# A change to a kernel

A Trainium2 kernel in Tile. Each change is traced through the code before it is run; then its result is given, and at the end why.

## The inputs

From the reference program:

~~~python
D_MODEL = 1024
BATCH = 1
SEQ = 2048
DEPTH = 1
MIX_WIDTH = D_MODEL
MLSTM_HEADS = 4
MLSTM_WIDTH = MIX_WIDTH // 2
MLSTM_V_DIM = MLSTM_WIDTH // MLSTM_HEADS
MLSTM_QK_DIM = MLSTM_V_DIM // 2
QK_WIDTH = MLSTM_HEADS * MLSTM_QK_DIM
QK_CONV = 4
CHUNK = 64
POOL_WIDTH = MIX_WIDTH - MLSTM_WIDTH
POOL_WINDOWS = (2, 4, 8, 16)
POOL_GROUPS = len(POOL_WINDOWS)
POOL_GROUP_DIM = POOL_WIDTH // POOL_GROUPS
D_FF = 2816
FFN_CONV = 3
EPS = 1e-6
SPLITS = (2 * QK_WIDTH,
          2 * QK_WIDTH + MLSTM_WIDTH,
          2 * QK_WIDTH + 2 * MLSTM_WIDTH,
          2 * QK_WIDTH + 2 * MLSTM_WIDTH + 2 * MLSTM_HEADS)
IN_WIDTH = SPLITS[-1] + POOL_WIDTH
kernel_name = "hymba_mlstm_multiscale_pool_convffn"
_drawn_inputs = setup_inputs
def setup_inputs(seed: int = 0) -> dict:
    key = jax.random.key(seed)
    ks = jax.random.split(key, 16)
    f32 = jnp.float32
    nrm = lambda k, shape, s: (jax.random.normal(k, shape, f32) * s).astype(f32)
    f_bias = jnp.broadcast_to(jnp.linspace(3.0, 6.0, MLSTM_HEADS, dtype=f32), (DEPTH, MLSTM_HEADS))
    b_gates = jnp.concatenate([nrm(ks[3], (DEPTH, MLSTM_HEADS), 0.1),
                               f_bias + nrm(ks[4], (DEPTH, MLSTM_HEADS), 0.1)], axis=-1)
    return {
        "x": nrm(ks[0], (BATCH, SEQ, D_MODEL), 1.0),
        "mix_norm": 1.0 + nrm(ks[1], (DEPTH, D_MODEL), 0.02),
        "w_in": nrm(ks[2], (DEPTH, D_MODEL, IN_WIDTH), D_MODEL ** -0.5),
        "b_gates": b_gates,
        "w_qk_conv": nrm(ks[5], (DEPTH, QK_CONV, 2 * QK_WIDTH), QK_CONV ** -0.5),
        "head_norm": 1.0 + nrm(ks[6], (DEPTH, MLSTM_WIDTH), 0.02),
        "w_pool": nrm(ks[7], (DEPTH, POOL_GROUPS, POOL_GROUP_DIM, POOL_GROUP_DIM), POOL_GROUP_DIM ** -0.5),
        "pool_scale": 1.0 + nrm(ks[8], (DEPTH, POOL_WIDTH), 0.02),
        "w_out": nrm(ks[9], (DEPTH, MIX_WIDTH, D_MODEL), MIX_WIDTH ** -0.5),
        "ffn_norm": 1.0 + nrm(ks[10], (DEPTH, D_MODEL), 0.02),
        "w_up": nrm(ks[11], (DEPTH, D_MODEL, 2 * D_FF), D_MODEL ** -0.5),
        "w_ffn_conv": nrm(ks[12], (DEPTH, FFN_CONV, 2 * D_FF), FFN_CONV ** -0.5),
        "b_ffn_conv": nrm(ks[13], (DEPTH, 2 * D_FF), 0.02),
        "w_down": nrm(ks[14], (DEPTH, D_FF, D_MODEL), D_FF ** -0.5),
        "final_norm": 1.0 + nrm(ks[15], (D_MODEL,), 0.02),
    }
def setup_inputs(seed=0):
    import zlib
    import numpy as np
    out = dict(_drawn_inputs(seed))
    spreads = {}
    factors = {'mix_norm': 3.136,
     'head_norm': 8.0,
     'pool_scale': 5.467,
     'ffn_norm': 4.608,
     'b_ffn_conv': 4.582,
     'final_norm': 2.864}
    for name, (base, spread) in spreads.items():
        noise = np.random.default_rng([zlib.crc32(name.encode()), seed]).standard_normal(out[name].shape)
        drawn = base * np.exp(spread * noise) if base else spread * noise
        out[name] = __import__('jax').numpy.asarray(drawn.astype(out[name].dtype))
    for name, factor in factors.items():
        out[name] = (out[name] * factor).astype(out[name].dtype)
    return out
~~~

## The kernel

This version passes the check below. Parts that the changes do not touch are left out, as marked.

~~~python
from contextlib import ExitStack
import concourse.bass as bass
import concourse.tile as tile
from concourse import mybir
F32 = mybir.dt.float32
F32R = mybir.dt.float32r
BF16 = mybir.dt.bfloat16
AF = mybir.ActivationFunctionType
ALU = mybir.AluOpType
AX = mybir.AxisListType
P = 128
SEQ = 2048
D = 1024
KT = D // P
BT = 512
NB = SEQ // BT
TT = BT // P
H = 4
DK = 64
DV = 128
VA = DV + 2
DFF = 2816
NJ = DFF // P
HT = 1024
HTT = HT // P
WINDOWS = (2, 4, 8, 16)
HALO = 16
EPS = 1e-6
V_MIX = 0
V_FFN = V_MIX + KT
V_HEAD = V_FFN + KT
V_PSC = V_HEAD + 4
V_QKC = V_PSC + 4
V_FC = V_QKC + 16
V_FB = V_FC + 2 * NJ * 3
V_BG = V_FB + 2 * NJ
V_N = V_BG + TT * 8
C_ID = 0
C_TRI = C_ID + P
C_TAB = C_TRI + P
C_N = C_TAB + 4 * HALO
GW = 32
NTMP = 6
NEG = -3.0e38
class Sides:
    def __init__(self):
        self.streams = []
    def add(self, steps, every=1):
        s = [steps, every, 0]
        self.streams.append(s)
        return s
    def tick(self):
        for s in list(self.streams):
            s[2] += 1
            if s[2] >= s[1]:
                s[2] = 0
                if next(s[0], self) is self:
                    self.streams.remove(s)
    def finish(self, *which):
        while any(s in self.streams for s in which or list(self.streams)):
            for s in which or list(self.streams):
                if s in self.streams and next(s[0], self) is self:
                    self.streams.remove(s)
def trunk(tc, x, xT, w_in, w_gate, w_pool, w_out, w_up, w_down, vecs, fin, cst, out):
    nc = tc.nc
    pe, act, dve, pool, sp = nc.tensor, nc.scalar, nc.vector, nc.gpsimd, nc.sync
    def f(ap):
        return ap.bitcast(F32)
    def split_h(h, src, scale=None):
        if scale is None:
            act.copy(out=h, in_=src)
        else:
            act.activation(h, src, AF.Copy, scale=scale)
    def split_l(h, l, src, scale=None):
        if scale is None:
            dve.tensor_tensor(out=l, in0=src, in1=f(h), op=ALU.subtract)
        else:
            dve.scalar_tensor_tensor(out=l, in0=src, scalar=scale, in1=f(h), op0=ALU.mult, op1=ALU.subtract)
    def split(h, l, src, scale=None):
        split_h(h, src, scale)
        split_l(h, l, src, scale)
    def products(o, terms, first=True, last=True):
        n = len(terms)
        for i, ((lh, ll), (rh, rl)) in enumerate(terms):
            pe.matmul(o, lhsT=lh, rhs=rh, start=first and i == 0, stop=False)
            pe.matmul(o, lhsT=lh, rhs=rl, start=False, stop=False)
            pe.matmul(o, lhsT=ll, rhs=rh, start=False, stop=last and i == n - 1)
    def paired_products(outs, terms, first=True):
        for n, (a, b) in enumerate(((0, 0), (0, 1), (1, 0))):
            for o, (l, r) in zip(outs, terms):
                pe.matmul(o, lhsT=l[a], rhs=r[b], start=first and n == 0, stop=n == 2)
    def parts(t, *idx):
        return t[(slice(None), 0) + idx], t[(slice(None), 1) + idx]
    sides = Sides()
    tick = sides.tick
    with ExitStack() as ctx:
        con = ctx.enter_context(tc.tile_pool(name="con", bufs=1, side="left"))
        psum = ctx.enter_context(tc.tile_pool(name="ps", bufs=2, space=bass.MemoryType.PSUM))
        dram = ctx.enter_context(tc.tile_pool(name="scr", bufs=1, space=bass.MemoryType.DRAM))
        sml = ctx.enter_context(tc.tile_pool(name="sml", bufs=2, side="left"))
        ctx.enter_context(tc.manual_schedule())
        def big():
            return psum.tile([P, 512], F32, tag="big", name="big", bufs=4)
        def bank(shape):
            return psum.tile(shape, F32, tag="mm", name="mm", bufs=2)
        def nbank(shape):
            return psum.tile(shape, F32, tag="num", name="num", bufs=2)
        def exp_ln_tables():
            act.preload_act_table_set("natural_log_exp_and_others")
        def wait(n):
            for _ in range(n):
                yield
        def rsqrt(ssq, n, scale, tables=False):
            v = sml.tile([P, n], F32, tag=f"rv{n}", name="rv")
            t = sml.tile([P, n], F32, tag=f"rt{n}", name="rt")
            y = sml.tile([P, n], F32, tag=f"ry{n}", name="ry")
            dve.tensor_scalar(v, ssq, scale, EPS, op0=ALU.mult, op1=ALU.add)
            if tables:
                exp_ln_tables()
            act.activation(t, v, AF.Ln)
            act.activation(y, t, AF.Exp, scale=-0.5)
            yield
            dve.tensor_tensor(out=t, in0=y, in1=y, op=ALU.mult)
            dve.tensor_tensor(out=t, in0=t, in1=v, op=ALU.mult)
            dve.tensor_scalar(t, t, -0.5, 1.5, op0=ALU.mult, op1=ALU.add)
            dve.tensor_tensor(out=y, in0=y, in1=t, op=ALU.mult)
            return y
        vec = con.tile([P, V_N], F32, name="vec")
        ident = con.tile([P, P], F32, name="ident")
        ones = con.tile([P, 1], F32, name="ones")
        ssq2 = con.tile([P, SEQ // P, 2], F32, name="ssq2")
        x2d = [dram.tile([P, D], F32, name=f"x2d{t}") for t in range(SEQ // P)]
        mix = tc.alloc_tile_pool(name="mix", bufs=1, side="left", reuse_waits="tile")
        sm1 = tc.alloc_tile_pool(name="sm1", bufs=2, side="right", reuse_waits="tile")
        ph1 = tc.alloc_tile_pool(name="ph1", bufs=1, side="right", reuse_waits="tile")
        hT = [ph1.tile([P, 2, BT], F32R, name=f"hT{k}") for k in range(KT)]
        mixT = [mix.tile([P, 2, BT], F32R, name=f"mixT{k}") for k in range(KT)]
# ... lines 138 to 144 left out
        def w_load(n):
            if n < len(units):
                raws[n] = mix.tile([P, 2, 512], F32, tag="wraw", name="wraw", bufs=2)
                sp.dma_start(raws[n], units[n])
        def w_split_h(n):
            if n < len(units):
                whl[n] = mix.tile([P, 2, 2, 512], F32R, tag="whl", name="whl", bufs=4)
                split_h(whl[n][:, 0], raws[n])
        def w_split_l(n):
            if n < len(units):
                split_l(whl[n][:, 0], whl[n][:, 1], raws.pop(n))
        used = [0]
        def project(op, evacuate, before=None):
            banks = [None] * 4
            for half in range(2):
# ... lines 160 to 180 left out
        flags = set()
        def until(*flag):
            while flag not in flags:
                yield
        def need(*flag):
            while flag not in flags:
                tick()
        free = {"mm": 2, "num": 2, "prs": 2, "tmp": NTMP, "kws": 1, "qss": 2}
        def take(ring, n=1):
            while free[ring] < n:
                yield
            free[ring] -= n
        def take_now(ring, n=1):
            while free[ring] < n:
                tick()
            free[ring] -= n
        def give(ring, n=1, lag=0):
            def later():
                yield from wait(lag)
                free[ring] += n
            if lag:
                sides.add(later())
            else:
                free[ring] += n
        def tmp():
            return ph1.tile([P, HALO + BT], F32, tag="tmp", name="tmp", bufs=NTMP)
        norm_r, norm_R = {}, {}
        def norm_scale(b):
            sq = sm1.tile([P, TT, 2], F32, tag="nsq", name="nsq")
            for t in range(TT):
                for i in range(2):
# ... lines 212 to 214 left out
                    if b or i:
                        yield from wait(2 if b else 1)
                    junk = ph1.tile([P, 512], BF16, tag="junk", name="junk")
                    act.activation(junk, xt[:, 0:512], AF.Square, accum_out=sq[:, t, i:i + 1])
                    give("tmp")
            ssq = sm1.tile([P, TT], F32, tag="nssq", name="nssq")
            dve.tensor_tensor(out=ssq, in0=sq[:, :, 0], in1=sq[:, :, 1], op=ALU.add)
            r = yield from rsqrt(ssq, TT, 1.0 / D)
            norm_r[b] = sm1.tile([P, TT], F32, tag="nr", name="nr")
            rs = sm1.tile([P, 2, TT], F32, tag="rs", name="rs")
            rh = sm1.tile([P, TT], F32R, tag="rh", name="rh")
# ... lines 226 to 231 left out
            dg = ph1.tile([P, 2, TT, P], F32R, tag="prs", name="prs", bufs=2)
            for i in range(2):
                dve.tensor_tensor(out=dg[:, i], in0=ident.unsqueeze(1).to_broadcast([P, TT, P]), in1=rs[:, i].unsqueeze(2).to_broadcast([P, TT, P]), op=ALU.mult)
            yield from wait(3)
            yield from take("mm")
            rp = bank([P, BT])
# ... lines 238 to 241 left out
            norm_R[b] = ph1.tile([P, BT], F32, tag="R", name="R", bufs=2)
# ... lines 243 to 245 left out
        def x_load(b, k):
            if b < NB and k < KT:
                xts[b, k] = ph1.tile([P, BT], F32, tag="xT", name="xT", bufs=2)
                sp.dma_start(xts[b, k], xT[b, k])
        def x_split(b, ks):
            for k in ks:
                g = vec[:, V_MIX + k:V_MIX + k + 1]
                xk = xts.pop((b, k))
                split_h(hT[k][:, 0], xk, g)
                yield
                split_l(hT[k][:, 0], hT[k][:, 1], xk, g)
                flags.add(("x", b, k))
                x_load(b, k + 2)
                yield
# ... lines 260 to 267 left out
        ones_r = ph1.tile([P, P], F32R, name="ones_r")
# ... lines 269 to 280 left out
        for _ in range(4):
            next(first)
        sides.add(first)
        tri = ph1.tile([P, P], F32R, name="tri")
        tab = ph1.tile([P, 4, HALO], F32, name="tab")
        cr = tmp()
        wgr = tmp()[:, 0:KT * 8].rearrange("p (k c) -> p k c", k=KT)
        wg = ph1.tile([P, KT, GW], F32R, name="wg")
        wpr = tmp()[:, 0:512]
        free["tmp"] -= 3
        wp = ph1.tile([P, 2, 512], F32R, name="wp")
        qk_halo = ph1.tile([P, 4, 3], F32, name="qk_halo")
        u = [ph1.tile([P, HALO + BT], F32, name=f"u{g}") for g in range(4)]
        C = ph1.tile([P, 2, VA], F32, name="C")
        c_now = ph1.tile([P, 2, 2, VA], F32R, tag="chl", name="chl", bufs=3)
        va = [ph1.tile([P, 2, H, VA], F32R, name=f"va{t}") for t in range(TT)]
        m_now = sm1.tile([1, TT + 1, H], F32, tag="mrow", name="mrow")
# ... lines 298 to 320 left out
        def in_op(b, channels):
            def op(w, kp, j, i):
                assert ("x", b, 2 * kp + j) in flags
                a, c = parts(hT[2 * kp + j]), parts(w, j)
                sl = slice(i * P, (i + 1) * P)
                if channels:
                    return (c[0][:, sl], c[1][:, sl]), a
                return (a[0][:, sl], a[1][:, sl]), c
            return op
        state = {}
        def gates(b):
            take_now("mm")
            gp = bank([GW, BT])
            for k in range(KT):
                for i in range(2):
                    pe.matmul(gp, lhsT=wg[:, k], rhs=hT[k][:, i], start=k == 0 and i == 0, stop=k == KT - 1 and i == 1)
            gl = ph1.tile([16, BT], F32, tag="gl", name="gl")
            act.copy(out=gl, in_=gp[0:16])
            give("mm")
            state["gl", b] = gl
            tick()
# ... lines 342 to 359 left out
        def in_phase(b):
            def qk_out(i, o):
# ... lines 362 to 364 left out
                if i == 0:
                    state["qk", b] = ph1.tile([P, 4, BT], F32, tag="qk", name="qk")
# ... lines 367 to 374 left out
            def v_out(t, o):
                if b:
                    need("hs", b - 1)
                split(va[t][:, 0, :, 0:DV], va[t][:, 1, :, 0:DV], o.rearrange("p (h c) -> p h c", h=H), norm_r[b][:, t:t + 1])
                flags.add(("v", b, t))
            def o_out(t, o):
                if b:
                    need("ho", b - 1)
                s = ph1.tile([P, 512], F32, tag=f"so{t}", name=f"so{t}")
                act.activation(s, o, AF.Copy, scale=norm_r[b][:, t:t + 1])
                state["so", b, t] = s
                if t == TT - 1:
                    for s in range(TT):
                        act.activation(state["so", b, s], state["so", b, s], AF.Sigmoid)
                    exp_ln_tables()
                    flags.add(("o", b))
            def u_out(g, o):
                if b:
                    need("pool", b - 1)
                dve.tensor_copy(u[g][:, 0:HALO], u[g][:, BT:BT + HALO])
                dve.tensor_tensor(out=u[g][:, HALO:], in0=o, in1=norm_R[b], op=ALU.mult)
# ... lines 396 to 407 left out
            def before(i):
                if i == 0 and b + 1 < NB:
                    sides.add(x_split(b + 1, range(KT)))
            project(in_op(b, True), u_out, before)
            flags.add(("u", b))
        def chain(b):
            nonlocal m_now
            gl = state.pop(("gl", b))
            yield from wait(3)
            yield from take("mm")
            gp = bank([P, TT, 16])
# ... lines 419 to 421 left out
            gt = sm1.tile([P, TT, 8], F32, tag="gt", name="gt")
# ... lines 423 to 427 left out
            lf = sm1.tile([P, TT, H], F32, tag="lf", name="lf")
            lfs = sm1.tile([P, 2, TT, H], F32R, tag="lfs", name="lfs")
            yield from until("qk", b)
            e = sm1.tile([P, TT, H], F32, tag="lfe", name="lfe")
            act.activation(e, gt[:, :, 4:8], AF.Abs)
            act.activation(e, e, AF.Exp, scale=-1.0)
            act.activation(e, e, AF.Ln, bias=ones)
            yield from wait(2)
            dve.scalar_tensor_tensor(out=lf, in0=gt[:, :, 4:8], scalar=0.0, in1=e, op0=ALU.min, op1=ALU.subtract)
            split_h(lfs[:, 0], lf)
            yield
            split_l(lfs[:, 0], lfs[:, 1], lf)
            yield from wait(3)
            yield from take("mm")
            bp = bank([P, TT * H])
# ... lines 443 to 445 left out
            bs = sm1.tile([P, TT * H], F32, tag="bs", name="bs")
            w = sm1.tile([P, TT * H], F32, tag="w", name="w")
            dve.tensor_copy(bs, bp)
            dve.tensor_tensor(out=w.rearrange("p (t h) -> p t h", t=TT), in0=gt[:, :, 0:4], in1=bs.rearrange("p (t h) -> p t h", t=TT), op=ALU.subtract)
            give("mm")
            yield from wait(2)
            yield from take("mm", 2)
            wt = bank([16, P])
# ... lines 454 to 457 left out
            ml = sm1.tile([16, P], F32, tag="ml", name="ml", bufs=1)
            br = sm1.tile([1, TT, H], F32, tag="br", name="br")
            dve.tensor_tensor_scan(ml, wt, ones[0:16].to_broadcast([16, P]), initial=NEG, op0=ALU.max, op1=ALU.mult)
            dve.tensor_copy(br.rearrange("p t h -> p (t h)"), bl)
            give("mm", 2)
            yield from wait(2)
            yield from take("mm")
            mp = bank([1, TT, H])
            pe.transpose(out=mp.rearrange("p t h -> p (t h)"), in_=ml[:, P - 1:P], identity=ident[0:16, 0:16])
            yield
            mr = sm1.tile([1, TT + 1, H], F32, tag="mrow", name="mrow")
# ... lines 469 to 472 left out
            give("mm")
            yield from wait(2)
            yield from take("mm")
            mc = bank([16, 1])
            pe.matmul(mc, lhsT=mr[:, 0:TT].rearrange("p t h -> p (t h)"), rhs=ones[0:1], start=True, stop=True)
            yield
            m = sm1.tile([16, 1], F32, tag="m", name="m")
            ng = sm1.tile([16, P], F32, tag="ng", name="ng", bufs=1)
            er = sm1.tile([16, P], F32, tag="er", name="er", bufs=1)
            rows = dram.tile([2, 16, P], F32, name=f"rows{b}")
# ... lines 483 to 487 left out
            give("mm")
            yield from wait(2)
            yield from take("mm")
            mt = bank([P, 16])
            pe.transpose(out=mt, in_=ng, identity=ident[0:16, 0:16])
            yield
            em = sm1.tile([P, 16], F32, tag="em", name="em")
# ... lines 495 to 502 left out
            spread(b, 1, rows)
            yield from wait(2)
            for c in range(TT):
                sides.add(chunk(b, c, w))
# ... lines 507 to 509 left out
        def spread(b, c, rows):
            mb = ph1.tile([P, H, P], F32, tag="mb", name="mb", bufs=2)
            eb = ph1.tile([P, 2, P], F32, tag="eb", name="eb", bufs=2)
            sp.dma_start(mb, rows[0, c * H:(c + 1) * H].partition_broadcast(P))
            for i in range(2):
                sp.dma_start(eb[i * DK:(i + 1) * DK], rows[1, c * H + i:(c + 1) * H:2].partition_broadcast(DK))
            state["spread", b, c] = mb, eb
        def chunk(b, c, w):
# ... lines 518 to 522 left out
            qks = ph1.tile([P, 2, 4, P], F32R, tag="qks", name="qks")
            split_h(qks[:, 0], qk[:, :, sl])
            dm = ph1.tile([P, H, P], F32, tag="dm", name="dm")
# ... lines 526 to 528 left out
            qs = ph1.tile([P, 2, P], F32, tag="qs", name="qs")
            qss = ph1.tile([P, 2, 2, P], F32R, tag="qss", name="qss", bufs=2)
            dec = sm1.tile([P, 2], F32, tag="dec", name="dec")
# ... lines 532 to 537 left out
            ek = sm1.tile([P, H], F32, tag="ek", name="ek")
# ... lines 539 to 547 left out
            kw = ph1.tile([P, H, DK], F32, tag="kw", name="kw")
            kws = ph1.tile([P, 2, 2, P], F32R, tag="kws", name="kws")
# ... lines 550 to 561 left out
            prs = ph1.tile([P, 2, H, P], F32R, tag="prs", name="prs", bufs=2)
# ... lines 563 to 578 left out
            c_now = ph1.tile([P, 2, 2, VA], F32R, tag="chl", name="chl", bufs=3)
# ... lines 580 to 589 left out
        def heads(b):
            for c in range(TT):
# ... lines 592 to 594 left out
                yield
                prs, qss, c_old = state.pop(("pq", b, c))
                so, em = state["so", b, c], state["em", b]
                nums = [nbank([P, 2, VA]) for _ in range(2)]
                rows = [slice(i * DK, (i + 1) * DK) for i in range(2)]
                for p in range(2):
                    for i in range(2):
                        products(nums[i][:, p], [(parts(prs, 2 * p + i), parts(va[c], 2 * p + i))], last=False)
                    paired_products([nums[i][:, p] for i in range(2)], [(parts(qss[q], p), parts(c_old[q], p)) for q in rows], first=False)
                give("prs")
                give("qss")
                yield
                den = sm1.tile([P, H], F32, tag="den", name="den")
                ssq = sm1.tile([P, H], F32, tag="hssq", name="hssq")
                rd = sm1.tile([P, H], F32, tag="rd", name="rd")
                for i in range(2):
                    act.activation(den[:, i::2], nums[i][:, :, DV], AF.Abs)
                dve.tensor_tensor(out=den, in0=den, in1=em[:, c * H:(c + 1) * H], op=ALU.max)
                dve.reciprocal(rd, den)
                for h in range(H):
                    junk = ph1.tile([P, P], BF16, tag="hjunk", name="hjunk")
                    act.activation(junk, nums[h % 2][:, h // 2, 0:DV], AF.Square, scale=rd[:, h:h + 1], accum_out=ssq[:, h:h + 1])
                yield
                r = yield from rsqrt(ssq, H, 1.0 / DV)
                dve.tensor_tensor(out=rd, in0=rd, in1=r, op=ALU.mult)
                for h in range(H):
                    s = so[:, h * P:(h + 1) * P]
                    dve.scalar_tensor_tensor(out=s, in0=nums[h % 2][:, h // 2, 0:DV], scalar=rd[:, h:h + 1], in1=s, op0=ALU.mult, op1=ALU.mult)
                give("num", 2, 1)
                yield
            flags.add(("hs", b))
        def pool_sums(b):
            yield from until("u", b)
            yield from until("hs", b)
            for g, win in enumerate(WINDOWS):
                s, m, lo = u[g], 1, HALO - win + 1
                while m < win:
                    lo += m
                    yield from take("tmp")
                    n = tmp()
                    pool.tensor_tensor(out=n[:, lo:], in0=s[:, lo:], in1=s[:, lo - m:HALO + BT - m], op=ALU.add)
                    if m > 1:
                        give("tmp")
                    s, m = n, 2 * m
                    yield
                yield from take("prs")
                yield
                if b == 0:
                    dve.tensor_tensor(out=s[:, HALO:2 * HALO], in0=s[:, HALO:2 * HALO], in1=tab[:, g], op=ALU.mult)
                dve.scalar_tensor_tensor(out=s[:, HALO:], in0=s[:, HALO:], scalar=1.0 / win, in1=u[g][:, HALO:], op0=ALU.mult, op1=ALU.subtract)
                d = ph1.tile([P, 2, BT], F32R, tag="prs", name="prs", bufs=2)
                split_h(d[:, 0], s[:, HALO:])
                yield
                split_l(d[:, 0], d[:, 1], s[:, HALO:])
                give("tmp")
                state["d", b, g] = d
                yield from wait(3)
                flags.add(("d", b, g))
        def pooling(b):
            yield from until("op", b - 1)
            for g in range(4):
                yield from until("d", b, g)
                yield from take("num")
                o = nbank([P, BT])
                gs = slice(g * P, (g + 1) * P)
                products(o, [((wp[:, 0, gs], wp[:, 1, gs]), parts(state.pop(("d", b, g))))])
                give("prs")
                yield
                split_h(mixT[4 + g][:, 0], o, vec[:, V_PSC + g:V_PSC + g + 1])
                yield
                split_l(mixT[4 + g][:, 0], mixT[4 + g][:, 1], o, vec[:, V_PSC + g:V_PSC + g + 1])
                give("num", 1, 1)
                flags.add(("mix", b, 4 + g))
            flags.add(("pool", b))
        def heads_out(b):
            yield from until("hs", b)
            hs = [state.pop(("so", b, t)) for t in range(TT)]
            yield from wait(2)
            for h in range(H):
                yield from take("mm")
                pt = bank([P, BT])
                for t in range(TT):
                    pe.transpose(out=pt[:, t * P:(t + 1) * P], in_=hs[t][:, h * P:(h + 1) * P], identity=ident)
                yield
                split_h(mixT[h][:, 0], pt, vec[:, V_HEAD + h:V_HEAD + h + 1])
                yield
                split_l(mixT[h][:, 0], mixT[h][:, 1], pt, vec[:, V_HEAD + h:V_HEAD + h + 1])
                give("mm", 1, 1)
                flags.add(("mix", b, h))
                yield
            flags.add(("ho", b))
        def out_proj(b, at=lambda hf: None):
            xr = {}
            def op(w, kp, j, i):
                need("mix", b, 2 * kp + j)
                a = parts(mixT[2 * kp + j])
                sl = slice(i * P, (i + 1) * P)
                return (a[0][:, sl], a[1][:, sl]), parts(w, j)
            for hf in range(2):
                cs = slice(hf * 512, (hf + 1) * 512)
                def load(t):
                    if t < TT:
                        g = b * TT + t
                        xr[t] = mix.tile([P, 512], F32, tag="xr", name="xr", bufs=3)
                        sp.dma_start(xr[t], x[g * P:(g + 1) * P, cs])
                def before(t):
                    if t == 0:
                        at(hf)
                        load(0)
                        load(1)
                def evacuate(t, o):
                    g = b * TT + t
                    dve.tensor_tensor(out=xr[t], in0=o, in1=xr[t], op=ALU.add)
                    junk = mix.tile([P, 512], BF16, tag="xjunk", name="xjunk")
                    act.activation(junk, xr[t], AF.Square, accum_out=ssq2[:, g, hf:hf + 1])
                    sp.dma_start(x2d[g][:, cs], xr[t])
                    load(t + 2)
                project(op, evacuate, before)
            flags.add(("op", b))
        flags.add(("op", -1))
        sides.add(setup())
        scales = {0: sides.add(norm_scale(0))}
        for b in range(NB):
            in_phase(b)
            sides.add(pool_sums(b))
            sides.add(pooling(b))
            if b == 0:
                sides.add(heads_out(b))
            elif b < NB - 1:
                out_proj(b - 1)
                sides.add(heads_out(b))
            else:
                def at(hf):
                    if hf:
                        sides.add(heads_out(b))
                out_proj(b - 1, at)
        ff1 = h2 = praw_halo = None
        def norm2(hh):
            t0 = hh * HTT
            s = sml.tile([P, HTT], F32, tag="s2", name="s2")
            dve.tensor_tensor(out=s, in0=ssq2[:, t0:t0 + HTT, 0], in1=ssq2[:, t0:t0 + HTT, 1], op=ALU.add)
            r = yield from rsqrt(s, HTT, 1.0 / D, tables=True)
            xs = {}
            def fetch(n):
                if n < HTT:
                    for i in range(2):
                        xs[n, i] = ff1.tile([P, 512], F32, tag="xn", name="xn", bufs=6)
                        sp.dma_start(xs[n, i], x2d[t0 + n // 2 * 2 + i][:, n % 2 * 512:(n % 2 + 1) * 512])
            def scale(n):
                if n < HTT:
                    for i in range(2):
                        t = n // 2 * 2 + i
                        pool.tensor_scalar(xs[n, i], xs[n, i], r[:, t:t + 1], 1.0, op0=ALU.mult, op1=ALU.mult)
            for n in range(3):
                fetch(n)
            yield from wait(2)
            for n in range(2):
                scale(n)
            yield from wait(2)
            for n in range(HTT):
                a, t = n // 4, n // 2 % 2 * 2
                yield from until("h2", hh, a)
                sl = slice(t * P, (t + 2) * P)
                for q in range(2):
                    kp = n % 2 * 4 + q * 2
                    yield from take("mm")
                    pt = bank([P, 2, 2 * P])
                    for k in range(2):
                        for i in range(2):
                            pe.transpose(out=pt[:, k, i * P:(i + 1) * P], in_=xs[n, i][:, (q * 2 + k) * P:(q * 2 + k + 1) * P], identity=ident)
                    if q == 0:
                        scale(n + 2)
                    else:
                        fetch(n + 3)
                    yield
                    for k in range(2):
                        split_h(h2[kp + k][a][:, 0, sl], pt[:, k], vec[:, V_FFN + kp + k:V_FFN + kp + k + 1])
                    yield
                    for k in range(2):
                        split_l(h2[kp + k][a][:, 0, sl], h2[kp + k][a][:, 1, sl], pt[:, k], vec[:, V_FFN + kp + k:V_FFN + kp + k + 1])
                    give("mm")
                if n % 4 == 3:
                    flags.add(("h2w", hh, a))
        uw, uraw, dw, draw = {}, {}, {}, {}
        NU = 2 * NJ * 2
        def up_load(n):
            if n < NU:
                uraw[n] = ff1.tile([P, KT, P], F32, tag="uraw", name="uraw", bufs=2)
                sp.dma_start(uraw[n], w_up[(n // 2) % NJ, n % 2])
        def up_h(n):
            if n < NU:
                uw[n] = ff1.tile([P, 2, KT, P], F32R, tag="uhl", name="uhl", bufs=3)
                split_h(uw[n][:, 0], uraw[n])
        def up_l(n):
            if n < NU:
                split_l(uw[n][:, 0], uw[n][:, 1], uraw.pop(n))
        def first_weights():
            for n in range(2):
                yield
                up_h(n)
                yield
                up_l(n)
                up_load(n + 2)
        def at(hf):
            nonlocal ff1, h2, praw_halo
            if hf == 0:
                need("pool", NB - 1)
                need("ho", NB - 1)
                ph1.release()
                sm1.release()
                ff1 = tc.alloc_tile_pool(name="ff1", bufs=1, side="right", reuse_waits="tile")
                h2 = [[ff1.tile([P, 2, 512], F32R, name=f"h2_{k}_{a}") for a in range(2)] for k in range(KT)]
                praw_halo = ff1.tile([P, 2 * NJ, 2], F32, name="praw_halo")
                dve.memset(praw_halo, 0.0)
                flags.update({("h2", 0, 0), ("h2", 0, 1)})
                up_load(0)
                up_load(1)
                sides.add(norm2(0))
                sides.add(first_weights(), every=4)
        out_proj(NB - 1, at)
        sides.finish()
        mix.release()
        ff2 = tc.alloc_tile_pool(name="ff2", bufs=1, side="left", reuse_waits="tile")
        fing = ff2.tile([P, D], F32, name="fing")
        acts, acc = {}, {}
        def down_load(n):
            if n < 2 * NJ:
                draw[n] = ff2.tile([P, D], F32, tag="draw", name="draw", bufs=2)
                j = n % NJ
                sp.dma_start(draw[n], w_down[j * P:(j + 1) * P, :])
        def down_split(n):
            if n < 2 * NJ:
                dw[n] = ff2.tile([P, 2, D], F32R, tag="dhl", name="dhl", bufs=3)
                split_h(dw[n][:, 0], draw[n])
                yield
                split_l(dw[n][:, 0], dw[n][:, 1], draw.pop(n))
                yield
        def acc_load(hh, t):
            acc[hh, t] = ff2.tile([P, D], F32, tag=f"acc{t}", name=f"acc{t}")
            sp.dma_start(acc[hh, t], x2d[hh * HTT + t])
        def activate(hh, j, a, pre, y, ah):
            cs = slice(a * 512, (a + 1) * 512)
            for gv in range(2):
                ch = gv * NJ + j
                yield from until("up", hh, j, a, gv)
                for n in (1, 0):
                    tap = vec[:, V_FC + 3 * ch + n:V_FC + 3 * ch + n + 1]
                    dve.scalar_tensor_tensor(out=y[gv], in0=pre[gv][:, n + a * 512:n + (a + 1) * 512], scalar=tap, in1=y[gv], op0=ALU.mult, op1=ALU.add)
                if a == 1 and hh == 0:
                    dve.tensor_copy(praw_halo[:, ch], pre[gv][:, HT:HT + 2])
                if gv == 0:
                    act.activation(y[0], y[0], AF.Silu)
                yield
            dve.tensor_tensor(out=y[0], in0=y[0], in1=y[1], op=ALU.mult)
            split_h(ah[:, 0, cs], y[0])
            yield
            split_l(ah[:, 0, cs], ah[:, 1, cs], y[0])
        def up(hh, j):
            m = 2 * (hh * NJ + j)
            ws = [uw.pop(m), uw.pop(m + 1)]
            ah = acts[hh, j] = ff2.tile([P, 2, HT], F32R, tag="ah", name="ah", bufs=3)
            pre = [ff2.tile([P, 2 + HT], F32, tag="praw", name="praw", bufs=2) for _ in range(2)]
            for gv in range(2):
                dve.tensor_copy(pre[gv][:, 0:2], praw_halo[:, gv * NJ + j])
            for a in range(2):
                y = [ff2.tile([P, 512], F32, tag="y", name="y", bufs=5) for _ in range(2)]
                sides.add(activate(hh, j, a, pre, y, ah))
                for gv in range(2):
                    ch = gv * NJ + j
                    need("h2w", hh, a)
                    o = big()
                    for kp in range(KT // 2):
                        products(o, [(parts(ws[gv], k), parts(h2[k][a])) for k in (2 * kp, 2 * kp + 1)], first=kp == 0, last=kp == KT // 2 - 1)
                        if kp < KT // 2 - 1:
                            tick()
                    act.copy(out=pre[gv][:, 2 + a * 512:2 + (a + 1) * 512], in_=o)
                    act.activation(y[gv], o, AF.Identity, scale=vec[:, V_FC + 3 * ch + 2:V_FC + 3 * ch + 3], bias=vec[:, V_FB + ch:V_FB + ch + 1])
                    flags.add(("up", hh, j, a, gv))
                    if a == 1 and gv == 0:
                        sides.add(up_next(m + 3))
                    tick()
                if j == NJ - 1 and hh == 0:
                    flags.add(("h2", 1, a))
        def up_next(n):
            up_h(n)
            yield
            up_l(n)
            up_load(n + 2)
            yield
        def down(hh, js):
            n0 = hh * NJ
            ws = [dw.pop(n0 + j) for j in js]
            ha = [acts.pop((hh, j)) for j in js]
            for t in range(HTT):
                sl = slice(t * P, (t + 1) * P)
                a = acc[hh, t]
                for hf in range(2):
                    cs = slice(hf * 512, (hf + 1) * 512)
                    o = (nbank, bank)[hf]([P, 512])
                    products(o, [((q[:, 0, sl], q[:, 1, sl]), (w[:, 0, cs], w[:, 1, cs])) for q, w in zip(ha, ws)])
                    dve.tensor_tensor(out=a[:, cs], in0=o, in1=a[:, cs], op=ALU.add)
                    tick()
                if js[-1] == NJ - 1:
                    sides.add(final(hh, t))
        def final(hh, t):
            a = acc[hh, t]
            ssq = sml.tile([P, 1], F32, tag="fssq", name="fssq")
            junk = ff2.tile([P, D], BF16, tag="y", name="y", bufs=5)
            act.activation(junk, a, AF.Square, accum_out=ssq)
            r = yield from rsqrt(ssq, 1, 1.0 / D, tables=hh == 0 or t == 0)
            dve.scalar_tensor_tensor(out=a, in0=a, scalar=r, in1=fing, op0=ALU.mult, op1=ALU.mult)
            g = hh * HTT + t
            sp.dma_start(out[g * P:(g + 1) * P, :], a)
            if hh == 0:
                acc_load(1, t)
        def prepare(hh, js):
            for j in js:
                yield from down_split(hh * NJ + j)
                down_load(hh * NJ + j + 2)
        down_load(0)
        down_load(1)
        for t in range(HTT):
            acc_load(0, t)
        sp.dma_start(fing, fin.partition_broadcast(P))
        for hh in range(2):
            for j in range(NJ):
                n = 2 * (hh * NJ + j)
                if j == NJ - 2 and hh == 0:
                    sides.add(norm2(1))
                sides.add(up_next(n + 2))
                if j % 2:
                    sides.add(prepare(hh, (j - 1, j)), every=4)
                up(hh, j)
                if j % 2 == 0 and j:
                    down(hh, (j - 2, j - 1))
            sides.finish() if hh else None
            down(hh, (NJ - 2,))
            down(hh, (NJ - 1,))
        sides.finish()
        ff2.release()
        ff1.release()
def kernel(**inputs):
    import numpy as np
    import concourse.bacc as bacc
    from concourse.bass_utils import run_bass_kernel_spmd
    def arr(name):
        return np.asarray(inputs[name], dtype=np.float32)
    def cols(v):
        return v.reshape(-1, P).T
# ... lines 944 to 947 left out
    vecs = np.concatenate([
        cols(arr("mix_norm")[0]), cols(arr("ffn_norm")[0]), cols(arr("head_norm")[0]), cols(arr("pool_scale")[0]),
        taps.reshape(4, 4, P).transpose(2, 1, 0).reshape(P, 16),
        ftaps.reshape(3, 2 * NJ, P).transpose(2, 1, 0).reshape(P, 2 * NJ * 3),
        cols(arr("b_ffn_conv")[0]),
        np.broadcast_to(arr("b_gates"), (P, TT, 8)).reshape(P, TT * 8),
# ... lines 954 to 959 left out
    arrays = {
# ... lines 961 to 965 left out
        "w_out": arr("w_out")[0].reshape(KT // 2, 2, P, 2, 512).transpose(3, 0, 2, 1, 4),
        "w_up": arr("w_up")[0].reshape(KT, P, 2, NJ, P).transpose(3, 2, 1, 0, 4),
        "w_down": arr("w_down")[0],
        "vecs": vecs,
# ... lines 970 to 974 left out
    args = [nc.dram_tensor(f"in_{n}", a.shape, F32, kind="ExternalInput").ap() for n, a in arrays.items()]
    o = nc.dram_tensor("out_0", (SEQ, D), F32, kind="ExternalOutput").ap()
# ... lines 977 to 981 left out
~~~

## The check

Each version is built for the chip and then run in the instruction-level simulator with its race detector on. The run must end, and the outputs must be finite and agree with the reference within bounds. A version can fail by a data race, a semaphore race, a deadlock, NaN or inf, wrong values, a read of memory that it has not written, or a refusal by the build. The simulator fills memory that was never written with NaN and refuses most reads of bytes that still belong to an earlier tile. Tile gives a tile its slot at its first write; tiles of one tag take their slots in the order in which the code first writes them, while other ready work may be reordered; a deadlock over slots is found when the kernel is built. The race detector takes semaphore waits and drains, with what follows from them, as order. Queue order serves between TensorE's matmuls and transposes, except in the row-tile case below; on another engine it does not order a compute instruction's write after an earlier compute instruction's read, whatever the distance. It also counts as data races, when nothing orders them, two engines on one PSUM bank and 32-partition quadrant, reads included; two matmuls from different row tiles of one tiling mode into one bank and quadrant; and two Pool instructions in which different Q7 cores both read or both write the same 16 partitions, the cores being counted from each operand's start partition. A wait on an engine's compute instruction covers its earlier compute instructions. Most reads of SBUF or PSUM bytes last written under another tensor's name are refused, padding included.

## Change 1, to the kernel above

~~~diff
--- before.py
+++ after.py
@@ -729,52 +729,52 @@
                         sides.add(heads_out(b))
                 out_proj(b - 1, at)
         ff1 = h2 = praw_halo = None
-        def norm2(hh):
+        r2 = {}
+        def scale2(hh):
             t0 = hh * HTT
             s = sml.tile([P, HTT], F32, tag="s2", name="s2")
             dve.tensor_tensor(out=s, in0=ssq2[:, t0:t0 + HTT, 0], in1=ssq2[:, t0:t0 + HTT, 1], op=ALU.add)
-            r = yield from rsqrt(s, HTT, 1.0 / D, tables=True)
-            xs = {}
-            def fetch(n):
-                if n < HTT:
-                    for i in range(2):
-                        xs[n, i] = ff1.tile([P, 512], F32, tag="xn", name="xn", bufs=6)
-                        sp.dma_start(xs[n, i], x2d[t0 + n // 2 * 2 + i][:, n % 2 * 512:(n % 2 + 1) * 512])
-            def scale(n):
-                if n < HTT:
-                    for i in range(2):
-                        t = n // 2 * 2 + i
-                        pool.tensor_scalar(xs[n, i], xs[n, i], r[:, t:t + 1], 1.0, op0=ALU.mult, op1=ALU.mult)
-            for n in range(3):
-                fetch(n)
-            yield from wait(2)
-            for n in range(2):
-                scale(n)
-            yield from wait(2)
-            for n in range(HTT):
+            r = yield from rsqrt(s, HTT, 1.0 / D)
+            r2[hh] = con.tile([P, HTT], F32, name=f"r2{hh}")
+            dve.tensor_copy(r2[hh], r)
+        xs = {}
+        def fetch(hh, n):
+            if n < HTT:
+                for i in range(2):
+                    t = n // 2 * 2 + i
+                    xs[n, i] = ff1.tile([P, 512], F32, tag="xn", name="xn", bufs=6)
+                    sp.dma_start(xs[n, i], x2d[hh * HTT + t][:, n % 2 * 512:(n % 2 + 1) * 512])
+                    pool.tensor_scalar(xs[n, i], xs[n, i], r2[hh][:, t:t + 1], 1.0, op0=ALU.mult, op1=ALU.mult)
+        def norm2(hh, odd):
+            ring, new = (("mm", bank), ("num", nbank))[odd]
+            for n in range(odd, HTT, 2):
                 a, t = n // 4, n // 2 % 2 * 2
                 yield from until("h2", hh, a)
                 sl = slice(t * P, (t + 2) * P)
                 for q in range(2):
                     kp = n % 2 * 4 + q * 2
-                    yield from take("mm")
-                    pt = bank([P, 2, 2 * P])
+                    yield from take(ring)
+                    pt = new([P, 2, 2 * P])
                     for k in range(2):
                         for i in range(2):
                             pe.transpose(out=pt[:, k, i * P:(i + 1) * P], in_=xs[n, i][:, (q * 2 + k) * P:(q * 2 + k + 1) * P], identity=ident)
-                    if q == 0:
-                        scale(n + 2)
-                    else:
-                        fetch(n + 3)
                     yield
                     for k in range(2):
                         split_h(h2[kp + k][a][:, 0, sl], pt[:, k], vec[:, V_FFN + kp + k:V_FFN + kp + k + 1])
+                    if q:
+                        fetch(hh, n + 3)
                     yield
                     for k in range(2):
                         split_l(h2[kp + k][a][:, 0, sl], h2[kp + k][a][:, 1, sl], pt[:, k], vec[:, V_FFN + kp + k:V_FFN + kp + k + 1])
-                    give("mm")
-                if n % 4 == 3:
-                    flags.add(("h2w", hh, a))
+                    give(ring)
+                if n % 4 >= 2:
+                    flags.add(("h2w", hh, a, odd))
+        def norm2_start(hh):
+            for n in range(3):
+                fetch(hh, n)
+            yield from wait(4)
+            for odd in range(2):
+                sides.add(norm2(hh, odd))
         uw, uraw, dw, draw = {}, {}, {}, {}
         NU = 2 * NJ * 2
         def up_load(n):
@@ -809,9 +809,13 @@
                 flags.update({("h2", 0, 0), ("h2", 0, 1)})
                 up_load(0)
                 up_load(1)
-                sides.add(norm2(0))
+                def start():
+                    yield from scale2(0)
+                    yield from norm2_start(0)
+                sides.add(start())
                 sides.add(first_weights(), every=4)
         out_proj(NB - 1, at)
+        sides.add(scale2(1))
         sides.finish()
         mix.release()
         ff2 = tc.alloc_tile_pool(name="ff2", bufs=1, side="left", reuse_waits="tile")
@@ -833,7 +837,6 @@
             acc[hh, t] = ff2.tile([P, D], F32, tag=f"acc{t}", name=f"acc{t}")
             sp.dma_start(acc[hh, t], x2d[hh * HTT + t])
         def activate(hh, j, a, pre, y, ah):
-            cs = slice(a * 512, (a + 1) * 512)
             for gv in range(2):
                 ch = gv * NJ + j
                 yield from until("up", hh, j, a, gv)
@@ -846,22 +849,24 @@
                     act.activation(y[0], y[0], AF.Silu)
                 yield
             dve.tensor_tensor(out=y[0], in0=y[0], in1=y[1], op=ALU.mult)
-            split_h(ah[:, 0, cs], y[0])
-            yield
-            split_l(ah[:, 0, cs], ah[:, 1, cs], y[0])
-        def up(hh, j):
+            split_h(ah[:, 0], y[0])
+            yield
+            split_l(ah[:, 0], ah[:, 1], y[0])
+            flags.add(("ah", hh, j, a))
+        def up(hh, j, middle=lambda: None):
             m = 2 * (hh * NJ + j)
             ws = [uw.pop(m), uw.pop(m + 1)]
-            ah = acts[hh, j] = ff2.tile([P, 2, HT], F32R, tag="ah", name="ah", bufs=3)
             pre = [ff2.tile([P, 2 + HT], F32, tag="praw", name="praw", bufs=2) for _ in range(2)]
             for gv in range(2):
                 dve.tensor_copy(pre[gv][:, 0:2], praw_halo[:, gv * NJ + j])
             for a in range(2):
-                y = [ff2.tile([P, 512], F32, tag="y", name="y", bufs=5) for _ in range(2)]
+                ah = acts[hh, j, a] = ff2.tile([P, 2, 512], F32R, tag="ah", name="ah", bufs=7)
+                y = [ff2.tile([P, 512], F32, tag="y", name="y", bufs=4) for _ in range(2)]
                 sides.add(activate(hh, j, a, pre, y, ah))
                 for gv in range(2):
                     ch = gv * NJ + j
-                    need("h2w", hh, a)
+                    for odd in range(2):
+                        need("h2w", hh, a, odd)
                     o = big()
                     for kp in range(KT // 2):
                         products(o, [(parts(ws[gv], k), parts(h2[k][a])) for k in (2 * kp, 2 * kp + 1)], first=kp == 0, last=kp == KT // 2 - 1)
@@ -875,6 +880,8 @@
                     tick()
                 if j == NJ - 1 and hh == 0:
                     flags.add(("h2", 1, a))
+                if a == 0:
+                    middle()
         def up_next(n):
             up_h(n)
             yield
@@ -884,29 +891,61 @@
         def down(hh, js):
             n0 = hh * NJ
             ws = [dw.pop(n0 + j) for j in js]
-            ha = [acts.pop((hh, j)) for j in js]
+            last = js[-1] == NJ - 1
+            if last:
+                ssq = sml.tile([P, HTT, 2], F32, tag="fssq", name="fssq")
+                if hh == 0:
+                    sides.add(finals(ssq))
             for t in range(HTT):
-                sl = slice(t * P, (t + 1) * P)
+                if t % 4 == 0:
+                    for j in js:
+                        need("ah", hh, j, t // 4)
+                    ha = [acts.pop((hh, j, t // 4)) for j in js]
+                sl = slice(t % 4 * P, (t % 4 + 1) * P)
                 a = acc[hh, t]
                 for hf in range(2):
                     cs = slice(hf * 512, (hf + 1) * 512)
-                    o = (nbank, bank)[hf]([P, 512])
+                    o = big()
                     products(o, [((q[:, 0, sl], q[:, 1, sl]), (w[:, 0, cs], w[:, 1, cs])) for q, w in zip(ha, ws)])
                     dve.tensor_tensor(out=a[:, cs], in0=o, in1=a[:, cs], op=ALU.add)
+                    if last:
+                        junk = ff1.tile([P, 512], F32, tag="xn", name="xn", bufs=6)
+                        act.activation(junk, a[:, cs], AF.Square, accum_out=ssq[:, t, hf:hf + 1])
                     tick()
-                if js[-1] == NJ - 1:
-                    sides.add(final(hh, t))
-        def final(hh, t):
-            a = acc[hh, t]
-            ssq = sml.tile([P, 1], F32, tag="fssq", name="fssq")
-            junk = ff2.tile([P, D], BF16, tag="y", name="y", bufs=5)
-            act.activation(junk, a, AF.Square, accum_out=ssq)
-            r = yield from rsqrt(ssq, 1, 1.0 / D, tables=hh == 0 or t == 0)
-            dve.scalar_tensor_tensor(out=a, in0=a, scalar=r, in1=fing, op0=ALU.mult, op1=ALU.mult)
+                if last:
+                    flags.add(("sq", hh, t))
+                    if hh:
+                        sides.add(final(ssq, t))
+        def store(hh, t, r, hf):
+            a, cs = acc[hh, t], slice(hf * 512, (hf + 1) * 512)
+            dve.scalar_tensor_tensor(out=a[:, cs], in0=a[:, cs], scalar=r, in1=fing[:, cs], op0=ALU.mult, op1=ALU.mult)
             g = hh * HTT + t
-            sp.dma_start(out[g * P:(g + 1) * P, :], a)
-            if hh == 0:
+            sp.dma_start(out[g * P:(g + 1) * P, cs], a[:, cs])
+        def finals(ssq):
+            yield from until("sq", 0, HTT - 1)
+            s = sml.tile([P, HTT], F32, tag="s2", name="s2")
+            dve.tensor_tensor(out=s, in0=ssq[:, :, 0], in1=ssq[:, :, 1], op=ALU.add)
+            r = yield from rsqrt(s, HTT, 1.0 / D, tables=True)
+            for t in range(HTT):
+                for hf in range(2):
+                    yield
+                    store(0, t, r[:, t:t + 1], hf)
                 acc_load(1, t)
+        def final(ssq, t):
+            v = sml.tile([P, 1], F32, tag="fv", name="fv")
+            z = sml.tile([P, 1], F32, tag="fz", name="fz")
+            y = sml.tile([P, 1], F32, tag="fy", name="fy")
+            dve.scalar_tensor_tensor(out=v, in0=ssq[:, t, 0:1], scalar=EPS * D, in1=ssq[:, t, 1:2], op0=ALU.add, op1=ALU.add)
+            if t == 0:
+                exp_ln_tables()
+            act.activation(z, v, AF.Ln, scale=1.0 / D)
+            act.activation(y, z, AF.Exp, scale=-0.5)
+            yield
+            dve.scalar_tensor_tensor(out=z, in0=y, scalar=v, in1=y, op0=ALU.mult, op1=ALU.mult)
+            dve.tensor_scalar(z, z, -0.5 / D, 1.5, op0=ALU.mult, op1=ALU.add)
+            dve.tensor_tensor(out=y, in0=y, in1=z, op=ALU.mult)
+            for hf in range(2):
+                store(1, t, y, hf)
         def prepare(hh, js):
             for j in js:
                 yield from down_split(hh * NJ + j)
@@ -919,17 +958,20 @@
         for hh in range(2):
             for j in range(NJ):
                 n = 2 * (hh * NJ + j)
-                if j == NJ - 2 and hh == 0:
-                    sides.add(norm2(1))
+                if j == NJ - 1 and hh == 0:
+                    sides.add(norm2_start(1))
                 sides.add(up_next(n + 2))
                 if j % 2:
                     sides.add(prepare(hh, (j - 1, j)), every=4)
-                up(hh, j)
-                if j % 2 == 0 and j:
+                if j == NJ - 1:
+                    up(hh, j, lambda: down(hh, (NJ - 4, NJ - 3)))
+                elif j == 0 and hh:
+                    up(hh, j, lambda: down(0, (NJ - 2, NJ - 1)))
+                else:
+                    up(hh, j)
+                if j % 2 == 0 and 0 < j < NJ - 2:
                     down(hh, (j - 2, j - 1))
-            sides.finish() if hh else None
-            down(hh, (NJ - 2,))
-            down(hh, (NJ - 1,))
+        down(1, (NJ - 2, NJ - 1))
         sides.finish()
         ff2.release()
         ff1.release()
~~~

### Trace

1. The diff, in order.
 - `norm2` splits into `scale2` (writes `r2[hh]`, a `con` tile [128,8]), `fetch` (six `xn` slots, DMA then Pool multiply) and two streams of `norm2(hh, odd)`, on `mm` and `num` banks. The flags become `("h2w", hh, a, odd)`.
 - `norm2_start` fetches n = 0..2, waits four ticks and adds both streams. `scale2(1)` is added after the last `out_proj`.
 - `ah` becomes [128,2,512] with bufs 7, `y` goes from 5 to 4 bufs, and the flag `("ah", hh, j, a)` is new.
 - `up` gains `middle`, called after a = 0.
 - `down` uses `big()` (4 banks) and squares into `xn` junk when last. `store`, `finals` and `final` are rewritten.
 - The main loop moves `down(hh, (18,19))` into the middle of `up(hh, 21)`, and `down(0, (20,21))` into the middle of `up(1, 0)`. `norm2_start(1)` starts at j = 21. The `dhl` ring keeps `bufs=3`.

2. Is `r2` written before Pool reads it? `start()` runs `scale2(0)` to its end and only then `norm2_start(0)`. `scale2(1)` is added before `sides.finish()`, which drains all streams, long before j = 21. The Pool operands are SBUF, and `r2[hh][:, t:t + 1]` is a [P,1] scalar. Both halves of `ssq2` for t 8..15 come from `out_proj` of blocks 2 and 3. Closed by `sides.finish()`.

3. Is `xs[n, i]` ever missing or stale for the streams? Even n = 0 fetches 3, odd n = 1 fetches 4, even 2 fetches 5, odd 3 fetches 6. Both streams move one step per tick, even first. After block 3's heads and pooling are finished by `need("pool", NB - 1)` and `need("ho", NB - 1)`, each ring has one user. So `fetch(hh, 3)` is issued in the even stream's second q, before odd n = 3 starts. The six slots hold three n; the transposes of n are traced before its slots are asked for by n + 3.

4. The arithmetic of `final`: v = ssq0 + EPS·D + ssq1, z = Ln(v/D), y = exp(-z/2). The Newton step multiplies y by 1.5 - 0.5·y·v·y/D. With v/D as the mean plus EPS this is the usual rsqrt refinement. `finals` sums the two halves and uses `rsqrt` over 8 columns; no other 8-column `rsqrt` is alive then. The numbers hold.

5. The `ah` ring: before the middle of `up(hh, 21)` the live tiles are 18, 19 and 20 with two each and (21,0), seven in all. (21,1) is the eighth, asked for after `down(18,19)` has read both halves of 18 and 19. A normal even j peaks at six. `need("ah", ...)` puts the splits before the matmuls in the trace. Seven is enough.

6. The weight ring of `down`: `dw[n] = ff2.tile([P, 2, D], F32R, tag="dhl", name="dhl", bufs=3)`. A normal pair: at odd j `prepare` splits (j-1, j), one step per four ticks, and the previous pair's `down` has been traced already at the end of j-1. At most two or three are alive there. At j = 20 the condition `0 < j < NJ - 2` is now false, so `down(0,(18,19))` is not traced. `dw[18]` and `dw[19]` are still unread when `sides.add(prepare(hh, (j - 1, j)), every=4)` runs at j = 21. Does `prepare` reach its fourth tile before `down(18,19)` ends?

7. Ticks from the add at hh = 0, j = 21. Half a = 0 of `up` has three ticks inside each product loop and one after, for two gv: 8 ticks, all needs being met.
 - Tick 4: `down_split(20)` writes `dw[20]`, the third slot.
 - Tick 8: its low part.
 - Then `middle()` starts `down(0,(18,19))`, with one tick per hf and 16 in all.
 - Tick 12, the fourth tick of `down` (t = 1, hf = 1): `down_load(22)`, then `split_h(dw[21][:, 0], ...)` on ScalarE. This is the fourth `dhl` tile against three slots.
 Its slot is that of `dw[18]`, which the matmuls of t = 2..7, traced later, still read. The ScalarE copy has to wait for the t = 7 matmuls.

8. Would that wait be merely slow, with TensorE reaching t = 7 alone? `down` takes `o = big()`, four banks, each freed by VectorE's `dve.tensor_tensor(out=a[:, cs], in0=o, ...)`. TensorE therefore needs VectorE to keep moving. Does VectorE meet something that waits for ScalarE behind the blocked copy?
 - `activate(0,21,0)`: gv 0 at tick 4, gv 1 at tick 8, `split_h` at 9, `split_l` at 10. It is done by then.
 - `norm2(1, odd)`: `flags.add(("h2", 1, a))` stands before `middle()`, and `norm2_start(1)` waited only four ticks, so both streams are ready. Tick 9 transposes, 10 `split_h`, 11 `split_l` and the next transposes, 12 `split_h` of q = 1, 13 `split_l`.
 These streams were added after `prepare`, so at tick 12 their `split_h` follows the blocked copy on ScalarE. The Trainium skill's page on PSUM says the ScalarE and VectorE queues are strict FIFO. At tick 13 VectorE's `split_l` reads `h`, which that ScalarE copy has not written.

9. The cycle: ScalarE's write of `dw[21]` waits for TensorE's last read of `dw[18]`; TensorE waits for a `big` bank freed by a VectorE add; that add stands behind `split_l`; `split_l` waits for ScalarE's `split_h`, behind the write of `dw[21]`. From tick 13 only a few more products fit in four banks, while twelve (t = 2..7, two halves) remain. A small shift of a tick would not help: the write must come after all 16 ticks of `down`, and `every=4` cannot delay it that far.

10. Remaining places. Junk squares in `down(0,(20,21))` take `xn` slots while `norm2(1)` for a = 1 may be ending; it has roughly the ticks it needs, and comes later than step 9. `acc_load(1, t)` has more than 20 ticks before `down(1,(0,1))` at j = 2. Activation tables: Silu may fall between Ln and Exp users, and the skill's ScalarE page says a compiler pass inserts any needed load. The body of `project` is left out; nothing above rests on it.

11. Weighing: values, operands and the `ah` ring hold. The `dhl` ring is asked for a fourth tile while the two oldest still have traced reads ahead, and the in-order engines close a loop. That is fixed by the trace order and not by timing, so the forecast is a deadlock over slots, probably found when the kernel is built.

Verdict before the run: it deadlocks (chance of passing: 5 in 100).

### Result

The version deadlocked.

~~~text
DeadlockException: Deadlock detected!
Tile dhl_11282 (needed by I-11283, InstTensorCopy from kernel.py::71) is waiting for a slot of tag 'dhl' (without tag= or offset=, a tile's tag is its name) of pool 'ff2' (bufs=3); all of that tag's slots are held by dhl_10862, dhl_10932, dhl_11182.
Tile xn_11367 (needed by I-11368, InstDMACopy from kernel.py::746) is waiting for a slot of tag 'xn' (without tag= or offset=, a tile's tag is its name) of pool 'ff1' (bufs=6); all of that tag's slots are held by xn_11150, xn_11153, xn_11286, xn_11289, xn_11294, xn_11297.
Tile mm_11344 (needed by I-11345, InstMatmult from kernel.py::760) is waiting for a slot of tag 'mm' (without tag= or offset=, a tile's tag is its name) of pool 'ps' (bufs=2); all of that tag's slots are held by mm_11260, mm_11310.
If the tiles on a line above must be live at the same time, raise bufs= for their tag or give some of them another tag.
  line 1019, in kernel: with tile.TileContext(nc) as tc:
~~~

## Trying a fix

Steps 6, 7 and 9 found it: dhl_11282 is `dw[21]`, and dhl_10862, dhl_10932 and dhl_11182 are `dw[18]`, `dw[19]` and `dw[20]`. The `xn_11367` and `mm_11344` lines follow from it. The last `prepare` must start after `down(hh, (NJ - 4, NJ - 3))`.

~~~diff
--- before.py
+++ after.py
@@ -962,8 +962,11 @@
                     sides.add(norm2_start(1))
                 sides.add(up_next(n + 2))
-                if j % 2:
+                if j % 2 and j < NJ - 1:
                     sides.add(prepare(hh, (j - 1, j)), every=4)
                 if j == NJ - 1:
-                    up(hh, j, lambda: down(hh, (NJ - 4, NJ - 3)))
+                    def middle():
+                        down(hh, (NJ - 4, NJ - 3))
+                        sides.add(prepare(hh, (j - 1, j)), every=2)
+                    up(hh, j, middle)
                 elif j == 0 and hh:
                     up(hh, j, lambda: down(0, (NJ - 2, NJ - 1)))
~~~

Every read of `dw[18]` and `dw[19]` now precedes the writes of `dw[20]` and `dw[21]`, so three slots serve. The second half of `up` gives 8 ticks, and `every=2` places the four split steps at 2, 4, 6 and 8, just before the pops of `down(1, (20,21))`. The `xn` transposes end by the seventh tick of `up(1, 0)`, before the junk tiles. SBUF space, nearly full, and a fault hidden so far remain the risks. Chance of passing: 80 in 100.

The patched version passed the check.

The run confirms that starting the last `prepare` after `down(hh, (NJ - 4, NJ - 3))` clears all three lines of the message; the patched version was not run on a chip. The patch cures the fault and keeps the moved `down`. It orders a little more than the slots need: `dw[20]` had a free third slot and could have been split earlier. The junk squares in `xn` pass unchanged, but no other tick order was tried.

## Why change 1 failed

The rule, from the code and the message: a tile needs a free slot, and where none is free, the remaining uses of the tile whose slot it takes must be able to run first. Before the change, `down` of 18 and 19 followed `up(hh, 20)`, so both were read before `prepare` started at j = 21. The condition `0 < j < NJ - 2` took that protection away.

On a chip. The build stops while the instructions are being ordered, so no program exists and nothing reaches a chip.

The trace in hindsight. The forecast was right. Steps 6 and 7 decided it, and the run of the patched version bears them out. The ids agree: the waiting `dhl` tile precedes four `xn` tiles, `xn_11286` to `xn_11297`, likely the n = 3 and n = 4 fetches of the same tick 12.

Step 9 closes the loop in the wrong place: "TensorE waits for a `big` bank freed by a VectorE add". The message has no `big` line. By the code, the adds before tick 13 can run, so only the products of ticks 14 and 15 hold `big` banks when TensorE reaches the tick 15 transposes. These wait for an `mm` bank that the blocked `split_l` would free. The message prints no engine queues, so this part is read from the code. Step 9 also asks too much with "the write must come after all 16 ticks of `down`": the last product is traced before the sixteenth tick, so a write in that tick would already follow every read.

Step 6 has one slip of wording. "Does `prepare` reach its fourth tile": `prepare` makes two tiles, 20 and 21; the fourth is the ring's.

Step 10's doubt about junk squares in `xn` is settled for the order of the patched version, which keeps them and passes. By the code, the last `xn` transposes are traced at the seventh tick of `up(1, 0)`, and the first junk tile comes after the eighth.

To carry over. When a consumer of a ring is moved later, count the tiles alive at the producer's next first write against `bufs`. If one is too many, follow the engine queues to see whether the remaining reads can still run.
